# A change to a kernel

A Trainium2 kernel in raw Bass. Each change is traced through the code before it is run; then its result is given, and at the end why.

## The inputs

From the reference program:

~~~python
D_MODEL = 1024
BATCH = 1
SEQ = 512
DEPTH = 1
D_PLE = 256
HEAD_DIM = 64
ROPE_DIM = HEAD_DIM // 4
ROPE_THETA = 500000.0
N_HEADS_A = 8
N_HEADS_B = 8
WIDTH_A = N_HEADS_A * HEAD_DIM
WIDTH_B = N_HEADS_B * HEAD_DIM
N_IDX_HEADS = 8
IDX_DIM = 64
TOPK_MAX = 256
Q_BLOCK = 128
EPS = 1e-6
NEG = -1e30
SPLITS = (WIDTH_A, HEAD_DIM, HEAD_DIM, WIDTH_A,
          N_IDX_HEADS * IDX_DIM, IDX_DIM, N_IDX_HEADS,
          WIDTH_B, WIDTH_B, WIDTH_B, N_HEADS_B, WIDTH_B)
D_IN = sum(SPLITS)
ROPE_THETA_2 = 10000.0
BLOCK = 128
SWA_HEADS = 8
SWA_KV_HEADS = 2
SWA_GROUP = SWA_HEADS // SWA_KV_HEADS
WINDOW = 128
MLA_HEADS = 8
MLA_NOPE_DIM = 64
MLA_ROPE_DIM = 32
MLA_V_DIM = 64
MLA_QK_DIM = MLA_NOPE_DIM + MLA_ROPE_DIM
Q_LORA_RANK = 384
KV_LORA_RANK = 256
D_FF = -(-8 * D_MODEL // (3 * 256)) * 256
IN_WIDTH = int(sum(IN_SIZES))
IN_OFFSETS = [int(v) for v in np.cumsum(IN_SIZES)[:-1]]
_drawn_inputs = setup_inputs
def setup_inputs(seed=0):
    out = dict(first_inputs(seed))
    for name, value in second_inputs(seed + 1).items():
        if name != "x":
            out[name + "_2"] = value
    return out
def setup_inputs(seed=0):
    import zlib
    import numpy as np
    out = dict(_drawn_inputs(seed))
    spreads = {}
    factors = {'g_post': 4.427,
     'g_ple': 4.707,
     'mix_norm_g_2': 8.0,
     'swa_sinks_2': 182.463,
     'q_norm_g_2': 8.0,
     'kv_norm_g_2': 8.0,
     'ffn_norm_g_2': 5.708,
     'final_norm_g_2': 23.931}
    for name, (base, spread) in spreads.items():
        noise = np.random.default_rng([zlib.crc32(name.encode()), seed]).standard_normal(out[name].shape)
        drawn = base * np.exp(spread * noise) if base else spread * noise
        out[name] = __import__('jax').numpy.asarray(drawn.astype(out[name].dtype))
    for name, factor in factors.items():
        out[name] = (out[name] * factor).astype(out[name].dtype)
    return out
~~~

## The kernel

This version passes the check below. Parts that the changes do not touch are left out, as marked.

~~~python
from contextlib import ExitStack
import numpy as np
import concourse.bass as bass
from concourse import mybir
F32 = mybir.dt.float32
F32R = mybir.dt.float32r
BF16 = mybir.dt.bfloat16
ALU = mybir.AluOpType
ACT = mybir.ActivationFunctionType
P = 128
S = 512
NB = S // P
D = 1024
KD = D // P
DH = 64
# ... lines 16 to 22 left out
QR, KVR, MR = 384, 256, 32
MQK = DH + MR
# ... lines 25 to 28 left out
O2_Q, O2_KV, O2_QL, O2_KVL, O2_GA, O2_GB = 0, 512, 768, 1152, 1440, 2464
# ... lines 30 to 56 left out
    for n, half, freqs in (
        ("1", 8, f(500000.0) ** (-np.arange(8, dtype=f) / f(8))),
        ("2", 32, f(10000.0) ** (-np.arange(0, 64, 2, dtype=f) / f(64))),
        ("3", 16, f(10000.0) ** (-np.arange(0, 32, 2, dtype=f) / f(32))),
    ):
# ... lines 62 to 65 left out
def plan_weights():
    chunks, units = [], {}
    def unit(name, rows, per, pieces):
        first, n = len(chunks), sum(w for _, _, w in pieces)
        sizes = per if isinstance(per, list) else [per] * (rows // P // per)
        k = 0
        for size in sizes:
            off, ps = 0, []
            for arr, col, w in pieces:
                ps.append((arr, k * P, col, w, off))
                off += w
            assert size * n <= CH
            chunks.append((size, n, ps, k))
            k += size
        units[name] = (first, len(sizes), rows // P, n)
    w1, w2 = "w_in", "w_in_2"
# ... lines 82 to 91 left out
    for n, arr in (("ya", "w_branch_a"), ("yb", "w_branch_b")):
# ... lines 93 to 100 left out
    for i in range(2):
        unit(f"pg{i}", D, 4, [("w_ple_gate", 512 * i, 512)])
    unit("sq", D, 4, [(w2, O2_Q, 512)])
    unit("skv", D, 8, [(w2, O2_KV, 256)])
# ... lines 105 to 117 stand in the diff
        unit(f"f{i}", D, 4, [("w_gate_2", 256 * i, 256), ("w_up_2", 256 * i, 256)])
    unit("down", DFF, 2, [("w_down_2", 0, D)])
    return chunks, units
CHUNKS, UNITS = plan_weights()
# ... lines 122 to 132 left out
def band_keys(b):
    return max(b - 1, 0), b + 1
# ... lines 135 to 154 stand in the diff
RING = 5
LAG_R, LAG_T, LAG_HI, LAG_LO, LAG_PV = 2, 4, 4, 5, 8
def plan_banks():
    count = [0] * 8
    use = {}
    def fill(stage, banks):
        use[stage] = []
        for b in banks:
# ... lines 163 to 192 stand in the diff
    fill("norm3", [6, 7])
    fill("sq", four); fill("norm4", [6, 7]); fill("skv", four)
    fill("ql", four); fill("kvl", four)
# ... lines 196 to 206 stand in the diff
        fill(f"f{i}", four)
    fill("xr", list(range(8))); fill("down", list(range(8)))
    return use
USE = plan_banks()
def build(nc, dram, out):
    ctx = ExitStack()
    with ctx:
        def sb(name, shape, dt=F32):
            return ctx.enter_context(nc.sbuf_tensor(name, shape, dt))
        def sem(name):
            return ctx.enter_context(nc.semaphore(name))
        def place(name, offset, shape, dt=F32):
            with ExitStack() as st:
                if offset:
                    st.enter_context(nc.sbuf_tensor("below_" + name, [P, int(offset * 256)], F32))
                return st.enter_context(nc.sbuf_tensor(name, shape, dt))
# ... lines 223 to 241 left out
        aH = sb("aH", [P, KD, S], F32R)
        aL = sb("aL", [P, KD, S], F32R)
        rB = sb("rB", [P, S])
        ssum = sb("ssum", [P, S])
        sq = sb("sq", [P, 2, S])
# ... lines 247 to 270 left out
        gA, gB = place("gA", 115, [P, NB, S]), place("gB", 32, [P, NB, S])
        sgM = [place("sgM0", 123, [P, NB, S]), place("sgM1", 0, [P, NB, S])]
        spA = place("spA", 44, [P, NB, H, P], F32R)
        sg, tmp = place("sg", 16, [P, 2, S]), place("tmp", 20, [P, 2, S])
        pH, pL = place("pH", 24, [P, 2, S], F32R), place("pL", 28, [P, 2, S], F32R)
        pr = place("pr", 32, [P, 2, S])
        uH, uL = place("uH", 40, [P, KD, S], F32R), place("uL", 56, [P, KD, S], F32R)
        yA, yB = place("yA", 72, [P, KD, S]), place("yB", 88, [P, KD, S])
# ... lines 279 to 291 left out
        kvl = place("kvl", 88, [P, NB, KVR + MR])
        ckH, ckL = place("ckH", 20, [P, 2, S], F32R), place("ckL", 24, [P, 2, S], F32R)
        mk = [place(f"mk{i}", 6 * i, [P, NB, 4, MQK]) for i in range(2)]
        uq = [place(f"uq{i}", 92.5 - 80.5 * i, [P, NB, QR]) for i in range(2)]
        mvS = place("mvS", 44, [P, 2, NB, H, DH], F32R)
# ... lines 297 to 305 stand in the diff
        gfin = place("gfin", 104, [P, D])
        xr = xT[:, :, :].rearrange("p a b -> p (a b)").rearrange("p (b d) -> p b d", b=NB)
        oT, eT = yB, yA
# ... lines 309 to 331 left out
        u_mul, u_hi_ready, u_lo_ready = sem("u_mul"), sem("u_hi_ready"), sem("u_lo_ready")
# ... lines 333 to 339 left out
        sg_ready, z_ready = sem("sg_ready"), sem("z_ready")
# ... lines 341 to 357 left out
        def wait_filled(eng, stage, i):
            b, n = USE[stage][i]
            eng.wait_ge(filled[b], n + 1)
        def wait_emptied(eng, stage, i):
            b, n = USE[stage][i]
            eng.wait_ge(emptied[b], n + 1)
        def bank_of(stage, i):
            return bank[USE[stage][i][0]]
        def empties(ins, stage, i):
            ins.then_inc(emptied[USE[stage][i][0]], 1)
# ... lines 368 to 395 left out
        block = ctx.enter_context(nc.Block())
        @block.sync
        def _(sp_):
            sp_.dma_start(gv[:], dram["gains"]).then_inc(gains_landed, 16)
            xv = dram["xT"].rearrange("(k p) t -> p k t", p=P)
            def load(c):
# ... lines 402 to 406 left out
                for arr, r0, c0, w, off in ps:
                    src = dram[arr][0, r0:r0 + per * P, c0:c0 + w].rearrange("(k p) n -> p k n", p=P)
# ... lines 409 to 426 left out
            for c in range(2, len(CHUNKS)):
# ... lines 428 to 445 left out
                if c == UNITS["wo0"][0] + 1:
                    sp_.wait_ge(u_lo_ready, 16)
                    sp_.dma_start(xT[:], xv).then_inc(x_back, 16)
                if c == UNITS["m2"][0]:
                    sp_.wait_ge(u_lo_ready, 8)
                    sp_.dma_start(pr[:], dram["pT"].rearrange("(k p) t -> p k t", p=P)).then_inc(p_landed, 16)
# ... lines 452 to 458 stand in the diff
                    sp_.wait_ge(ff_lo, NF)
                    sp_.dma_start(gfin[:], dram["final_norm_g_2"].broadcast_to([P, D])).then_inc(small_landed, 16)
# ... lines 461 to 465 left out
        def _(pool):
            pool.memset(ones[:], 1.0).then_inc(ones_ready, 1)
            next_chunk = [0]
            def lo_through(c_end):
                for c in range(next_chunk[0], min(c_end + 1, len(CHUNKS))):
                    n = CHUNKS[c][0] * CHUNKS[c][1]
                    pool.wait_ge(w_hi_ready, c + 1)
                    pool.tensor_tensor(out=w_lo[:, c % 2, 0:n], in0=w_raw[:, c % 2, 0:n],
                                       in1=w_hi[:, c % 2, 0:n].bitcast(F32), op=ALU.subtract).then_inc(w_lo_ready, 1)
                    next_chunk[0] = c + 1
# ... lines 476 to 481 left out
            def lo_quarter(c, q):
                n = CHUNKS[c][0] * CHUNKS[c][1] // 4
                at = slice(q * n, q * n + n)
                if q == 0:
                    pool.wait_ge(w_hi_ready, c + 1)
                ins = pool.tensor_tensor(out=w_lo[:, c % 2, at], in0=w_raw[:, c % 2, at],
# ... lines 488 to 491 left out
            def scale_rows(name, sc_):
                a = ATT[name]
                for i in range(NU):
                    h, b = a.units[i]
                    n = (a.keys(b)[1] - a.keys(b)[0]) * P
                    pool.wait_ge(row_inv, a.index * NU + i + 1)
                    s = sc_[:, i % RING, 0:n]
# ... lines 499 to 505 stand in the diff
                        pool.wait_ge(scaled, a.index * NU + i + 1)
                        split_head(h + 2)
            def split_pair(j):
                for p, t in enumerate((qbT, kbT)):
                    pool.wait_ge(pair_hi_ready, 2 * j + p + 1)
                    pool.tensor_tensor(out=pair_lo(p, j), in0=t[:, j, :], in1=pair_hi(p, j).bitcast(F32),
                                       op=ALU.subtract).then_inc(pair_lo_ready, 1)
            def split_head(h):
                for p, (t, m_) in enumerate(((mqT, mQ), (mkT, mK))):
                    pool.wait_ge(mla_hi_ready, 2 * h + p + 1)
                    pool.tensor_tensor(out=m_[0:MQK, h % 2, 1, :], in0=t[0:MQK, h, :],
                                       in1=m_[0:MQK, h % 2, 0, :].bitcast(F32), op=ALU.subtract).then_inc(mla_lo_ready, 1)
                pool.wait_ge(mla_lo_ready, 2 * h + 2)
# ... lines 519 to 521 left out
            lo_through(UNITS["ga"][0] + 1)
# ... lines 523 to 531 stand in the diff
            lo_through(len(CHUNKS) - 1)
        @block.scalar
        def _(act):
            nxt = [0]
            def hi_through(c_end):
                for c in range(nxt[0], min(c_end + 1, len(CHUNKS))):
                    n = CHUNKS[c][0] * CHUNKS[c][1]
                    act.wait_ge(w_landed[c % 2], landed[c])
                    if c >= 2:
                        wait_used(act, c - 2)
                    act.activation(w_hi[:, c % 2, 0:n], w_raw[:, c % 2, 0:n], ACT.Copy).then_inc(w_hi_ready, 1)
                    nxt[0] = c + 1
            def ahead(unit):
                first, n, _, _ = UNITS[unit]
                hi_through(first + n)
            def evac(stage, i, dst, src=None, scale=1.0):
                wait_filled(act, stage, i)
                src = bank_of(stage, i)[:] if src is None else src
                empties(act.activation(dst, src, ACT.Copy, scale=scale), stage, i)
            def square(n, j, src):
                base = 8 * (n - 1)
# ... lines 553 to 559 left out
            def hi_half(c, q):
                n = CHUNKS[c][0] * CHUNKS[c][1] // 2
                at = slice(q * n, q * n + n)
# ... lines 563 to 569 left out
            def silu(g, j):
# ... lines 571 to 576 stand in the diff
                for i in range(NU + LAG_PV + 1):
                    if i > LAG_PV and (i - LAG_PV) % NB == 0:
                        h = (i - LAG_PV) // NB - 1
# ... lines 580 to 582 left out
                    if LAG_HI <= i < NU + LAG_HI:
# ... lines 584 to 587 left out
                        act.activation(p_views(a, u, pt, 0), t_view(a, u), ACT.Copy).then_inc(p_hi, 1)
                    if 0 <= i < NU:
# ... lines 590 to 592 left out
                        act.wait_ge(biased, a.index * NU + i + 1)
                        act.activation(s, s, ACT.Exp, bias=nbias[:, i:i + 1], scale=scale,
                                       accum_out=sums[:, i:i + 1]).then_inc(exped, 1)
# ... lines 596 to 607 stand in the diff
                for b in range(NB):
                    act.activation(st[:, b, :, 0:DH], tm_[:, b, :].rearrange("p (h d) -> p h d", h=H),
                                   ACT.Copy).then_inc(split_hi, 1)
            def twice_high(dst, src):
                for c in range(2):
                    act.activation(dst[:, :, c * DH:(c + 1) * DH], src, ACT.Copy).then_inc(split_hi, 1)
# ... lines 614 to 659 left out
            exps("fox", sp, pT, attB)
# ... lines 661 to 665 left out
            for j in range(H):
                evac("t.qa", j, qaS[:, j, :])
            hi_through(UNITS["m0"][0] + 1)
            exps("dsa", sp, pT, attA)
# ... lines 670 to 687 stand in the diff
                        act.activation(sg[:, j % 2, :], sg[:, j % 2, :], ACT.Sigmoid).then_inc(sg_ready, 1)
                        if n >= 2:
                            t = 4 * (n - 2) + j
                            if t >= 1:
                                hi_z(t - 1, y, zH, base)
                hi_z(7, y, zH, base)
# ... lines 694 to 700 stand in the diff
            for n in range(2):
                ahead(f"wo{n}")
# ... lines 703 to 769 left out
            for stage, tiles, dst, g, base in (("t.cq", 3, cqH, "q", 0), ("t.ck", 2, ckH, "kv", 3)):
                for j in range(tiles):
# ... lines 772 to 778 stand in the diff
                ahead(f"uq{i}")
                for b in range(NB):
                    evac(f"uq{i}", b, uq[i][:, b, :], src=bank_of(f"uq{i}", b)[:, 0:QR])
                ahead(f"ukv{i}")
                for b in range(NB):
                    src = bank_of(f"ukv{i}", b)[:].rearrange("p (h d) -> p h d", h=4)
# ... lines 785 to 798 stand in the diff
                wait_emptied(act, f"wp{j // 4}", j % 4)
                act.activation(aH[:, j, :], xT[:, j, :], ACT.Copy, scale=gv[:, GV["ffn"] + j:GV["ffn"] + j + 1]).then_inc(a_hi_ready, 1)
# ... lines 801 to 824 left out
        def _(dve):
            steps, ropes = [0], [0]
            def link(ins):
                steps[0] += 1
                ins.then_inc(dve_step, 1)
                dve.wait_ge(dve_step, steps[0])
            def mult(o, a, b):
                return dve.tensor_tensor(out=o, in0=a, in1=b, op=ALU.mult)
            def add_sq(n, j):
                base = 8 * (n - 1)
# ... lines 835 to 874 left out
            def evac(stage, i, dst, src=None):
                wait_filled(dve, stage, i)
                empties(dve.tensor_copy(dst, bank_of(stage, i)[:] if src is None else src), stage, i)
            def softmax(name, sc_, pt, k_bias):
                a = ATT[name]
                scale = MQK ** -0.5 if name == "mla" else DH ** -0.5
                for i in range(NU + LAG_LO):
# ... lines 882 to 899 left out
                    if 0 <= i < NU:
# ... lines 901 to 904 left out
                        else:
                            dve.tensor_scalar(nbias[:, i:i + 1], mx[:, i:i + 1], -scale, None,
                                              ALU.mult).then_inc(biased, 1)
                    if i >= LAG_LO:
                        u = i - LAG_LO
                        dve.wait_ge(p_hi, a.index * NU + u + 1)
# ... lines 911 to 913 left out
                    if name == "fox" and i in PAIR_HI_AT:
# ... lines 915 to 923 stand in the diff
            def split_pair(j):
# ... lines 925 to 929 left out
            def split_head(h):
                if h >= 2:
                    wait_filled(dve, "mla.l", NB * (h - 1) - 1)
                for t, m_ in ((mqT, mQ), (mkT, mK)):
                    dve.tensor_copy(m_[0:MQK, h % 2, 0, :], t[0:MQK, h, :]).then_inc(mla_hi_ready, 1)
            splits = [0]
            def split_low(tm_, st):
                for b in range(NB):
                    splits[0] += 1
                    dve.wait_ge(split_hi, splits[0])
                    dve.tensor_tensor(out=st[:, b, :, DH:P], in0=tm_[:, b, :].rearrange("p (h d) -> p h d", h=H),
                                      in1=st[:, b, :, 0:DH].bitcast(F32), op=ALU.subtract).then_inc(split_lo, 1)
            def twice_low(dst, hi, src):
                splits[0] += 2
                dve.wait_ge(split_hi, splits[0])
# ... lines 945 to 957 stand in the diff
                    link(mult(y[1][:, t, :], sg[:, q % 2, :], y[1][:, t, :]))
                    dve.tensor_tensor(out=y[0][:, t, :], in0=y[0][:, t, :], in1=y[1][:, t, :],
                                      op=ALU.add).then_inc(z_ready, 1)
                def low(t):
                    dve.wait_ge(u_hi_ready, 2 * base + 8 + t + 1)
# ... lines 963 to 969 stand in the diff
                    if 1 <= q <= 16:
                        prod(q - 1)
                    if q >= 10:
                        low(q - 10)
# ... lines 974 to 1024 left out
            for b in range(1, NB):
                lo, hi = span[b]
                ins = dve.tensor_tensor(out=sc[:, hi - P:hi], in0=sc[:, hi - P:hi], in1=tab("causal")[:, 3 * P:4 * P],
# ... lines 1028 to 1066 left out
                    lambda h, b: tab("causal")[:, 3 * P:4 * P] if b == 0 else sc[:, span[b][0]:span[b][1]])
            dve.wait_ge(*att_done("fox"))
# ... lines 1069 to 1075 stand in the diff
                        dve.wait_ge(u_lo_ready, i - 1)
                    dve.wait_ge(gate_ready, i + 1)
                    mult(tmp[:, i % 2, :], att[:, i % 4, :], g[:, i % 4, :]).then_inc(u_mul, 1)
                if i >= 1:
# ... lines 1080 to 1086 stand in the diff
                                  op=ALU.subtract).then_inc(p_lo_ready, 1)
            def residual(n, gname, after, gnext):
# ... lines 1089 to 1151 left out
            dve.wait_ge(*att_done("swa"))
            wait_emptied(dve, "swa.t", NU - 1)
            for i in range(2):
                for b in range(NB):
# ... lines 1156 to 1190 stand in the diff
                    wait_filled(dve, f"wp{j // 4}", j % 4)
                    empties(dve.tensor_tensor(out=xT[:, j, :], in0=bank_of(f"wp{j // 4}", j % 4)[:], in1=xT[:, j, :],
# ... lines 1193 to 1219 left out
            for step in range(NB + 1):
                if step < NB:
                    for half in range(2):
# ... lines 1223 to 1226 left out
                        ins = dve.tensor_tensor(out=part, in0=bank_of("down", i)[:], in1=part, op=ALU.add)
# ... lines 1228 to 1235 left out
        def _(pe):
# ... lines 1237 to 1243 left out
            def gemm(unit, in_hi, in_lo, token_major, in_ready=None, between=None, k_first=0, by_rows=False):
                first, n_chunks, _, _ = UNITS[unit]
                for c in range(first, first + n_chunks):
                    if c != first + n_chunks - 1 or by_rows:
                        for k in range(CHUNKS[c][0]):
                            if between and CHUNKS[c][3] + k == UNITS[unit][2] - 1:
                                between()
                            for j in range(4):
                                part(unit, c, j, in_hi, in_lo, token_major, in_ready, k_first, k, k + 1)
                    else:
                        for j in range(4):
                            part(unit, c, j, in_hi, in_lo, token_major, in_ready, k_first, 0, CHUNKS[c][0])
            def part(unit, c, j, in_hi, in_lo, token_major, in_ready, k_first, k0, k1):
                first, n_chunks, total, n = UNITS[unit]
# ... lines 1258 to 1263 left out
                wh, wl = w_view(w_hi, c), w_view(w_lo, c)
                for k in range(k0, k1):
# ... lines 1266 to 1272 stand in the diff
                        pairs = ((ah[:, tok], wh[:, k, :]), (ah[:, tok], wl[:, k, :]), (al[:, tok], wh[:, k, :]))
                    else:
# ... lines 1275 to 1299 left out
            def side(name, at, to):
                units = SIDE[name]
                steps = [(u, *s) for u, groups in zip(units, (((0, 1), (2, 3)), (range(NB),))) for s in side_steps(u, groups)]
                for u, c, j, k in steps[at:to]:
# ... lines 1304 to 1311 stand in the diff
                        k0, k1 = a.keys(b)
                        if b == 0 and name == "fox":
# ... lines 1314 to 1319 left out
                            ins = pe.matmul(o, q, k, start=(m == 0), stop=(m == len(pairs) - 1))
                        if name == "fox":
# ... lines 1322 to 1329 stand in the diff
                        k0, k1 = a.keys(b)
                        pe.wait_ge(scaled, a.index * NU + u + 1)
                        o = open_bank(name + ".t", u)
                        for at, kb in enumerate(p_order(a, h, b)):
                            src = sc_[:, u % RING, (kb - k0) * P:(kb - k0 + 1) * P]
                            ins = pe.transpose(o[:, at * P:(at + 1) * P], src, ident[:])
                        fills(ins, name + ".t", u)
                    if i >= LAG_PV + NB - 1 and (i - LAG_PV + 1) % NB < 2:
                        h, half = (i - LAG_PV + 1) // NB - 1, (i - LAG_PV + 1) % NB
# ... lines 1339 to 1345 left out
                        for kb in ((0, 3), (1, 2))[half]:
                            q0, q1 = a.queries(kb)
                            cols = slice(q0 * P, q1 * P)
                            at = p_place(a, h, kb, q0)
                            for m, (vp, pp) in enumerate(((0, 0), (0, 1), (1, 0))):
                                probs = pt[:, pp, at:at + q1 - q0, :].rearrange("p k q -> p (k q)")
                                ins = pe.matmul(o[:, cols], values(h, kb, vp), probs,
                                                start=(kb == 0 and m == 0), stop=(kb == 2 and m == 2),
# ... lines 1354 to 1361 stand in the diff
                def wait(kk):
                    pe.wait_ge(a_hi_ready, 8 * n + kk + 1)
                    pe.wait_ge(a_lo_ready, 8 * n + kk + 1)
                return wait
            def u_from(stage, n):
                def wait(kk):
                    if stage:
                        wait_emptied(pe, stage, n + kk)
                    else:
                        pe.wait_ge(u_lo_ready, n + kk + 1)
                return wait
# ... lines 1373 to 1401 left out
                ins = pe.matmul(o[0:H, :], lf[:, 3, jb * H:(jb + 1) * H], tab("cum")[:, (3 - jb) * P:(3 - jb) * P + S],
                                start=(jb == 0), stop=(jb == NB - 1))
# ... lines 1404 to 1409 stand in the diff
            for k in range(CHUNKS[first][0]):
                for j in range(NB):
                    part("gb", first, j, aH, aL, False, None, 0, k, k + 1)
            for j in range(H):
                if j == 0:
                    pe.wait_ge(split_lo, 2 * NB + 6)
# ... lines 1416 to 1421 stand in the diff
                      lambda h, kb, m: vaS[:, m, kb, :], sp, pT)
            for n, u in enumerate(("ya0", "ya1", "yb0", "yb1")):
# ... lines 1424 to 1442 left out
            for j in range(H):
                turn_tile("t.sq", j, lambda b: sp2[:, b, j, :].bitcast(F32))
# ... lines 1445 to 1453 stand in the diff
            for j in range(H):
                wait_emptied(pe, "t.sq", j)
# ... lines 1456 to 1459 left out
            def turn_mq(i):
                pe.wait_ge(roped, 6 + 2 * NB + i)
                for j in range(4):
                    turn_tile(f"t.mq{i}", j, lambda b: uq[i][:, b, j * MQK:(j + 1) * MQK], rows=MQK)
            def turn_mk(i):
                pe.wait_ge(kr_copied, 2)
                pe.wait_ge(mk_ready, 4 * i + 4)
                for j in range(4):
# ... lines 1468 to 1479 stand in the diff
                q, k = mQ[0:MQK, h % 2], mK[0:MQK, h % 2]
# ... lines 1481 to 1492 stand in the diff
                gemm(f"f{f}", aH, aL, False)
            for i in range(8):
                b, half = i // 2, i % 2
# ... lines 1496 to 1499 left out
            first, n_chunks, _, _ = UNITS["down"]
            for c in range(first, first + n_chunks):
# ... lines 1502 to 1505 left out
                per = CHUNKS[c][0]
                for i in range(8):
                    b, half = i // 2, i % 2
# ... lines 1509 to 1511 left out
                    for k in range(per):
                        kk = (c - first) * per + k
# ... lines 1514 to 1523 left out
def kernel(**inputs):
# ... lines 1525 to 1535 left out
    dram = {n: nc.dram_tensor(f"in_{n}", a.shape, mybir.dt.from_np(a.dtype), kind="ExternalInput").ap()
# ... lines 1537 to 1541 left out
~~~

## The check

Each version is built for the chip and then run in the instruction-level simulator with its race detector on. The run must end, and the outputs must be finite and agree with the reference within bounds. A version can fail by a data race, a semaphore race, a deadlock, NaN or inf, wrong values, a read of memory that it has not written, or a refusal by the build. The simulator fills memory that was never written with NaN and refuses most reads of bytes that still belong to an earlier tile. The race detector takes semaphore waits and drains, with what follows from them, as order. Queue order serves between TensorE's matmuls and transposes, except in the row-tile case below; on another engine it does not order a compute instruction's write after an earlier compute instruction's read, whatever the distance. It also counts as data races, when nothing orders them, two engines on one PSUM bank and 32-partition quadrant, reads included; two matmuls from different row tiles of one tiling mode into one bank and quadrant; and two Pool instructions in which different Q7 cores both read or both write the same 16 partitions, the cores being counted from each operand's start partition. A wait on an engine's compute instruction covers its earlier compute instructions. Most reads of SBUF or PSUM bytes last written under another tensor's name are refused, padding included.

## Change 1, to the kernel above

~~~diff
--- before.py
+++ after.py
@@ -105,13 +105,15 @@
     unit("ql", D, 4, [(w2, O2_QL, QR)])
     unit("kvl", D, 4, [(w2, O2_KVL, KVR + MR)])
     for i in range(2):
+        unit(f"n{i}", D, 4, [(w2, O2_GA + 512 * i, 512)])
+    for i in range(2):
         unit(f"uq{i}", QR, 3, [("w_uq_2", 384 * i, 384)])
         unit(f"ukv{i}", KVR, 2, [("w_ukv_2", 512 * i, 512)])
-    for n, arr in (("za", "w_o_swa_2"), ("zb", "w_o_mla_2")):
-        for i in range(2):
+    for i in range(2, 4):
+        unit(f"n{i}", D, 4, [(w2, O2_GA + 512 * i, 512)])
+    for i in range(2):
+        for n, arr in (("za", "w_o_swa_2"), ("zb", "w_o_mla_2")):
             unit(f"{n}{i}", WA, 4, [(arr, 512 * i, 512)])
-    for i in range(4):
-        unit(f"n{i}", D, 4, [(w2, O2_GA + 512 * i, 512)])
     for i in range(2):
         unit(f"wp{i}", D, 4, [("w_out_2", 512 * i, 512)])
     for i in range(DFF // 256):
@@ -135,20 +137,22 @@
 ATT = {n: Attn(n, i, k) for i, (n, k) in enumerate((("fox", causal_keys), ("dsa", causal_keys),
                                                     ("swa", band_keys), ("mla", causal_keys)))}
 NU = NB * H
-SIDE = {"fox": ("ga", "qa"), "dsa": ("m0", "m1")}
+SIDE = {"fox": ("ga", "qa"), "dsa": ("m0", "m1"), "swa": ("n0", "n1"), "mla": ("n2", "n3")}
 def side_steps(unit, groups):
     first, n, _, _ = UNITS[unit]
     return [(c, j, k) for tiles in groups for c in range(first, first + n) for j in tiles
             for k in range(CHUNKS[c][0])]
-SIDE_FIRST, SIDE_ALL, SIDE_FROM = 8, 32, 2
-SIDE_TAIL, SIDE_NEXT = 29, 38
-SIDE_HI, SIDE_LO = (20, 27), (20, 27)
-def side_count(i):
-    done = SIDE_FIRST + min(SIDE_ALL - SIDE_FIRST, max(0, i - SIDE_FROM + 1))
-    return done + 2 * max(0, i - SIDE_TAIL + 1)
-def side_end(tile):
+SIDE_ALL, SIDE_FROM, SIDE_NEXT = 32, 2, 38
+SIDE_FIRST = {"fox": 8, "dsa": 8, "swa": 8, "mla": 16}
+SIDE_TAIL = {"fox": (29, 2), "dsa": (29, 2), "swa": (29, 2), "mla": (22, 1)}
+SIDE_SPLIT = {"fox": (20, 27), "dsa": (20, 27), "swa": (20, 27), "mla": (12, 19)}
+def side_count(name, i):
+    first, (start, per) = SIDE_FIRST[name], SIDE_TAIL[name]
+    done = first + min(SIDE_ALL - first, max(0, i - SIDE_FROM + 1))
+    return done + per * max(0, i - start + 1)
+def side_end(name, tile):
     step = 12 + 4 * (tile % 2) + 16 * (tile // 2)
-    return next(i for i in range(NU + 9) if side_count(i) >= step)
+    return next(i for i in range(NU + 9) if side_count(name, i) >= step)
 PAIR_HI_AT, PAIR_LO_AT = {1: 1, 5: 2, 13: 3}, {0: 1, 3: 2, 11: 3}
 ROUNDS_FIRST, ROUNDS_NEXT = 10, 3
 PT_W = NB * (NB + 1)
@@ -163,30 +167,28 @@
             use[stage].append((b, count[b]))
             count[b] += 1
     four = [0, 1, 2, 3]
-    def attention(name, side=False):
+    def attention(name):
         a = ATT[name]
         use[name + ".l"], use[name + ".t"], use[name + ".o"] = [], [], []
         for i in range(NU):
-            for stage, b in ((".l", (4, 5)[i % 2] if side else (4, 5, 2)[i % 3]), (".t", (6, 7, 3)[i % 3])):
+            for stage, b in ((".l", (4, 5)[i % 2]), (".t", (6, 7, 3)[i % 3])):
                 use[name + stage].append((b, count[b]))
                 count[b] += 1
         for h in range(H):
-            b = 0 if side else h % 2
-            use[name + ".o"].append((b, count[b]))
-            count[b] += 1
-        if side:
-            fill(SIDE[name][0], [1, 2, 1, 2])
-            fill(SIDE[name][1], [1, 2, 4, 5])
+            use[name + ".o"].append((0, count[0]))
+            count[0] += 1
+        fill(SIDE[name][0], [1, 2, 1, 2])
+        fill(SIDE[name][1], [1, 2, 4, 5])
     fill("qi", four); fill("norm1", [6, 7]); fill("sm", four)
     fill("qb", four)
     fill("t.qi", [4, 5, 6, 7] * 2); fill("t.ki", [4, 5])
     fill("idx", [4 + i % 4 for i in range(24)])
     fill("t.ka", [4, 5]); fill("cum", [6])
     fill("kb", four); fill("vb", four)
-    attention("fox", True)
+    attention("fox")
     fill("gb", four)
     fill("t.qa", [6, 7, 4, 5] * 2)
-    attention("dsa", True)
+    attention("dsa")
     for n in ("ya0", "ya1", "yb0", "yb1", "m2", "m3", "wo0", "wo1", "e0"):
         fill(n, four)
     fill("norm2", [6, 7]); fill("e1", four); fill("pg0", four); fill("pg1", four)
@@ -196,11 +198,12 @@
     fill("t.sq", [4, 5, 6, 7] * 2); fill("t.sk", [4, 5, 6, 7])
     fill("t.cq", [4, 5, 6]); fill("t.ck", [7, 4])
     attention("swa")
-    fill("uq0", four); fill("ukv0", four); fill("t.mq0", [4, 5, 6, 7])
-    fill("uq1", four); fill("t.mk0", [4, 5, 6, 7])
-    fill("ukv1", four); fill("t.mq1", [4, 5, 6, 7]); fill("t.mk1", [4, 5, 6, 7])
+    for i in range(2):
+        fill(f"uq{i}", four); fill(f"ukv{i}", [4, 5, 6, 7])
+    fill("t.mq0", [4, 5, 6, 7]); fill("t.mk0", [0, 3, 4, 5])
+    fill("t.mq1", [6, 7, 0, 3]); fill("t.mk1", [4, 5, 6, 7])
     attention("mla")
-    for n in ("za0", "za1", "zb0", "zb1", "n0", "n1", "n2", "n3", "wp0", "wp1"):
+    for n in ("za0", "zb0", "za1", "zb1", "wp0", "wp1"):
         fill(n, four)
     fill("f0", four); fill("norm5", [6, 7])
     for i in range(1, DFF // 256):
@@ -297,9 +300,15 @@
         mqT, mkT = place("mqT", 60, [P, H, S]), place("mkT", 76, [P, H, S])
         mQ, mK = place("mQ", 28, [P, 2, 2, S], F32R), place("mK", 36, [P, 2, 2, S], F32R)
         oB = place("oB", 20, [P, NB, S])
-        sg2 = place("sg2", 16, [P, 2, S])
+        sgN0, sgN1, sgN3 = place("sgN0", 115, [P, NB, S]), place("sgN1", 123, [P, NB, S]), place("sgN3", 28, [P, NB, S])
+        sgN2 = place("sgN2", 110.5, [P, S])
+        gates2 = ([sgN0[:, j, :] for j in range(NB)] + [sgN1[:, j, :] for j in range(NB)]
+                  + [sq[:, 0, :], sq[:, 1, :], ssum[:], sgN2[:]] + [sgN3[:, j, :] for j in range(NB)])
+        gates1 = [t[:, j, :] for t in sgM for j in range(NB)]
         uH2, uL2 = place("uH2", 40, [P, KD, S], F32R), place("uL2", 56, [P, KD, S], F32R)
-        yA2, yB2 = place("yA2", 72, [P, KD, S]), place("yB2", 88, [P, KD, S])
+        yA2, yB2 = place("yA2", 72, [P, KD, S]), place("yB2", 88, [P, 2, S])
+        zH2, zL2 = place("zH2", 92, [P, NB, S], F32R), place("zL2", 100, [P, NB, S], F32R)
+        z_hi, z_lo = ([t[:, j, :] for t in pair for j in range(NB)] for pair in ((zH2, uH2), (zL2, uL2)))
         NF = DFF // P
         fH, fL = place("fH", 16, [P, NF, S], F32R), place("fL", 60, [P, NF, S], F32R)
         fg, fu = place("fg", 104, [P, 2, S]), place("fu", 108, [P, 2, S])
@@ -452,7 +461,7 @@
                 if c == UNITS["skv"][0]:
                     sp_.wait_ge(x_new, 16)
                     sp_.dma_start(x_dram, xT[:].rearrange("p k t -> p (k t)")).then_inc(x_stored, 16)
-                if c == UNITS["n0"][0]:
+                if c == UNITS["za0"][0]:
                     wait_emptied(sp_, "mla.o", H - 1)
                     sp_.dma_start(xT[:].rearrange("p k t -> p (k t)"), x_dram).then_inc(x_back, 16)
                 if c == UNITS["down"][0] + 4:
@@ -499,7 +508,7 @@
                     pool.tensor_scalar(s, s, rsum[:, i:i + 1], 1.0, ALU.mult, ALU.mult).then_inc(scaled, 1)
                     if name == "fox" and i in PAIR_LO_AT:
                         split_pair(PAIR_LO_AT[i])
-                    for n, at in enumerate(SIDE_LO if name in SIDE else ()):
+                    for n, at in enumerate(SIDE_SPLIT[name]):
                         if at <= i < at + 4:
                             lo_quarter(UNITS[SIDE[name][1]][0] + n, i - at)
                     if name == "mla" and b == NB - 1 and h + 2 < H:
@@ -523,9 +532,9 @@
             scale_rows("fox", sp)
             lo_through(UNITS["m0"][0] + 1)
             scale_rows("dsa", sp)
-            lo_through(UNITS["kvl"][0] + UNITS["kvl"][1])
+            lo_through(UNITS["n0"][0] + 1)
             scale_rows("swa", sc2)
-            lo_through(UNITS["ukv1"][0] + UNITS["ukv1"][1])
+            lo_through(UNITS["n2"][0] + 1)
             for h in range(2):
                 split_head(h)
             scale_rows("mla", sc2)
@@ -571,6 +580,10 @@
                 wait_emptied(act, ("ga", "gb")[g], j)
                 t = (gA, gB)[g][:, j, :]
                 act.activation(t, t, ACT.Silu).then_inc(gate_ready, 1)
+            def gate_sigmoid(block, q):
+                wait_emptied(act, ("m", "n")[block - 1] + str(q // NB), q % NB)
+                t = (gates1, gates2)[block - 1][q]
+                act.activation(t, t, ACT.Sigmoid).then_inc(sg_ready, 1)
             def exps(name, sc_, pt, att):
                 a = ATT[name]
                 scale = MQK ** -0.5 if name == "mla" else DH ** -0.5
@@ -596,12 +609,14 @@
                         if name == "swa":
                             act.activation(rsum[:, i:i + 1], snk[:, 0, h:h + 1], ACT.Exp,
                                            bias=nbias[:, i:i + 1]).then_inc(sinked, 1)
-                    for n, at in enumerate(SIDE_HI if name in SIDE else ()):
+                    for n, at in enumerate(SIDE_SPLIT[name]):
                         if at <= i < at + 2:
                             hi_half(UNITS[SIDE[name][1]][0] + n, i - at)
                     if name == "dsa" and i > NU:
                         silu((i - NU - 1) // NB, (i - NU - 1) % NB)
-                    if name in SIDE and SIDE_NEXT <= i < SIDE_NEXT + 2:
+                    if name == "mla" and i > NU:
+                        gate_sigmoid(2, i - NU - 1)
+                    if SIDE_NEXT <= i < SIDE_NEXT + 2:
                         hi_half(UNITS[SIDE[name][1]][0] + 2, i - SIDE_NEXT)
             def split_high(tm_, st, n_roped):
                 act.wait_ge(roped, n_roped)
@@ -670,18 +685,17 @@
             for i in range(8):
                 act.wait_ge(u_mul, i + 1)
                 act.activation(uH[:, i, :], tmp[:, i % 2, :], ACT.Copy).then_inc(u_hi_ready, 1)
-            ahead("ya0")
-            def mix(first, names, y, zH, sg, base, early):
-                for q in range(4 * len(early)):
-                    wait_emptied(act, f"{names[2]}{q // 4}", q % 4)
-                    t = early[q // 4][:, q % 4, :]
-                    act.activation(t, t, ACT.Sigmoid).then_inc(sg_ready, 1)
+                if i == 3:
+                    ahead("ya0")
+            def mix(names, y, zH, sg, base):
+                for q in range(8):
+                    gate_sigmoid(1, q)
                 for n, (u, t) in enumerate(((names[0] + "0", y[0]), (names[0] + "1", y[0]),
                                             (names[1] + "0", y[1]), (names[1] + "1", y[1]))):
                     ahead(u)
                     for j in range(NB):
                         evac(u, j, t[:, 4 * (n % 2) + j, :])
-                for n in range(len(early), 4):
+                for n in range(2, 4):
                     ahead(f"{names[2]}{n}")
                     for j in range(NB):
                         wait_emptied(act, f"{names[2]}{n}", j)
@@ -694,7 +708,7 @@
             def hi_z(t, y, zH, base):
                 act.wait_ge(z_ready, base + t + 1)
                 act.activation(zH[:, t, :], y[0][:, t, :], ACT.Copy).then_inc(u_hi_ready, 1)
-            mix(None, ("ya", "yb", "m"), (yA, yB), uH, sg, 0, sgM)
+            mix(("ya", "yb", "m"), (yA, yB), uH, sg, 0)
             for j in range(2):
                 act.wait_ge(p_landed, 16)
                 act.activation(pH[:, j, :], pr[:, j, :], ACT.Copy).then_inc(p_hi_ready, 1)
@@ -772,7 +786,7 @@
                     wait_filled(act, stage, j)
                     act.activation(dst[:, j, :], bank_of(stage, j)[:], ACT.Copy,
                                    scale=gv[:, GV[g] + j:GV[g] + j + 1]).then_inc(c_hi_ready, 1)
-            hi_through(UNITS["kvl"][0] + UNITS["kvl"][1])
+            hi_through(UNITS["n0"][0] + 1)
             exps("swa", sc2, pT2, oA)
             wait_emptied(act, "swa.t", NU - 1)
             for i in range(2):
@@ -785,14 +799,28 @@
                     wait_filled(act, f"ukv{i}", b)
                     act.activation(mk[i][:, b, :, 0:DH], src[:, :, 0:DH], ACT.Copy).then_inc(mk_ready, 1)
                     act.activation(mvS[:, 0, b, 4 * i:4 * i + 4, :], src[:, :, DH:2 * DH], ACT.Copy).then_inc(split_hi, 1)
-            wait_emptied(act, "t.mk1", 3)
-            hi_through(UNITS["ukv1"][0] + UNITS["ukv1"][1])
+            hi_through(UNITS["n2"][0] + 1)
+            for i in range(2):
+                for j in range(4):
+                    evac(f"t.mk{i}", j, mkT[0:MQK, 4 * i + j, :], src=bank_of(f"t.mk{i}", j)[0:MQK, :])
+            wait_emptied(act, "t.mq1", 3)
             exps("mla", sc2, pT2, oB)
             for i in range(8):
                 o = (oA, oB)[i // 4]
                 act.wait_ge(*att_done("swa" if i < 4 else "mla"))
                 act.activation(uH2[:, i, :], o[:, i % 4, :], ACT.Copy).then_inc(u_hi_ready, 1)
-            mix(None, ("za", "zb", "n"), (yA2, yB2), uH2, sg2, 8, ())
+                if i == 3:
+                    ahead("za0")
+            for q in range(8, 16):
+                gate_sigmoid(2, q)
+            ahead("zb0")
+            for t in range(KD):
+                if t in (3, 7):
+                    ahead(f"za{t // 4}" if t == 3 else "zb1")
+                if t == 4:
+                    ahead("zb1")
+                act.wait_ge(z_ready, 8 + t + 1)
+                act.activation(z_hi[t], yA2[:, t, :], ACT.Copy).then_inc(u_hi_ready, 1)
             for j in range(KD):
                 if j % 4 == 0:
                     ahead(f"wp{j // 4}")
@@ -915,9 +943,10 @@
                         split_pair(PAIR_HI_AT[i])
                     if name == "mla" and i < NU and i % NB == NB - 1 and i // NB + 2 < H:
                         split_head(i // NB + 2)
-                    for j in range(NB if name in SIDE else 0):
-                        if i == side_end(j) + 1:
-                            gate_tile(SIDE[name][0], j, (gA if name == "fox" else sgM[0])[:, j, :])
+                    for j in range(NB):
+                        if i == side_end(name, j) + 1:
+                            gate_tile(SIDE[name][0], j, {"fox": gA[:, j, :], "dsa": gates1[j], "swa": gates2[j],
+                                                         "mla": gates2[2 * NB + j]}[name])
             def gate_tile(unit, j, dst):
                 wait_filled(dve, unit, j)
                 empties(mult(dst, bank_of(unit, j)[:], rB[:]), unit, j)
@@ -945,13 +974,12 @@
                 for c in range(2):
                     dve.tensor_tensor(out=dst[:, :, c * DH:(c + 1) * DH], in0=src,
                                       in1=hi[:, :, c * DH:(c + 1) * DH].bitcast(F32), op=ALU.subtract).then_inc(split_lo, 1)
-            def mix(names, y, zH, zL, sg, base, early):
+            def mix(names, y, zH, zL, sg, base):
                 def prod(q):
                     dve.wait_ge(sg_ready, 2 * base + q + 1)
                     if q < 8:
                         wait_emptied(dve, f"{names[0]}{q // 4}", q % 4)
-                        gate = early[q // 4][:, q % 4, :] if q // 4 < len(early) else sg[:, q % 2, :]
-                        link(mult(y[0][:, q, :], gate, y[0][:, q, :]))
+                        link(mult(y[0][:, q, :], gates1[q], y[0][:, q, :]))
                         return
                     t = q - 8
                     wait_emptied(dve, f"{names[1]}{t // 4}", t % 4)
@@ -963,7 +991,7 @@
                     dve.tensor_tensor(out=zL[:, t, :], in0=y[0][:, t, :], in1=zH[:, t, :].bitcast(F32),
                                       op=ALU.subtract).then_inc(u_lo_ready, 1)
                 for q in range(18):
-                    if 4 * len(early) <= q < 16:
+                    if 8 <= q < 16:
                         n, j = q // 4, q % 4
                         wait_filled(dve, f"{names[2]}{n}", j)
                         empties(mult(sg[:, q % 2, :], bank_of(f"{names[2]}{n}", j)[:], rB[:]), f"{names[2]}{n}", j)
@@ -1069,7 +1097,7 @@
             dve.wait_ge(*att_done("dsa"))
             for i in range(9):
                 if i >= 5:
-                    gate_tile("m1", i - 5, sgM[1][:, i - 5, :])
+                    gate_tile("m1", i - 5, gates1[NB + i - 5])
                 if i < 8:
                     att, g = ((attA, gA), (attB, gB))[i // 4]
                     if i >= 2:
@@ -1080,7 +1108,7 @@
                     dve.wait_ge(u_hi_ready, i)
                     dve.tensor_tensor(out=uL[:, i - 1, :], in0=tmp[:, (i - 1) % 2, :],
                                       in1=uH[:, i - 1, :].bitcast(F32), op=ALU.subtract).then_inc(u_lo_ready, 1)
-            mix(("ya", "yb", "m"), (yA, yB), uH, uL, sg, 0, sgM)
+            mix(("ya", "yb", "m"), (yA, yB), uH, uL, sg, 0)
             for j in range(2):
                 dve.wait_ge(p_hi_ready, j + 1)
                 dve.tensor_tensor(out=pL[:, j, :], in0=pr[:, j, :], in1=pH[:, j, :].bitcast(F32),
@@ -1156,35 +1184,57 @@
                     kr = kvl[:, b, KVR:KVR + MR].rearrange("p (o d) -> p o d", o=1).broadcast_to([P, 4, MR])
                     ins = dve.tensor_copy(mk[i][:, b, :, DH:MQK], kr)
                 ins.then_inc(kr_copied, 1)
+            for j in range(NB):
+                gate_tile("n1", j, gates2[NB + j])
             for i in range(2):
                 for b in range(NB):
                     wait_emptied(dve, f"uq{i}", b)
                 uq4 = uq[i][:, :, :].rearrange("p b (h d) -> p b h d", h=4)
                 rope_blocks(uq4[:, :, :, DH:MQK], 4, 16, "3", rp3)
-                if i == 1:
-                    for j in range(4):
-                        evac("t.mk0", j, mkT[0:MQK, j, :], src=bank_of("t.mk0", j)[0:MQK, :])
-                    wait_emptied(dve, "t.mk0", 3)
-                    for h in range(2):
-                        split_head(h)
                 for b in range(NB):
                     splits[0] += 1
                     dve.wait_ge(split_hi, splits[0])
                     src = bank_of(f"ukv{i}", b)[:].rearrange("p (h d) -> p h d", h=4)
                     empties(dve.tensor_tensor(out=mvS[:, 1, b, 4 * i:4 * i + 4, :], in0=src[:, :, DH:2 * DH],
                                               in1=mvS[:, 0, b, 4 * i:4 * i + 4, :].bitcast(F32), op=ALU.subtract), f"ukv{i}", b)
+            for i in range(2):
                 for j in range(4):
                     evac(f"t.mq{i}", j, mqT[0:MQK, 4 * i + j, :], src=bank_of(f"t.mq{i}", j)[0:MQK, :])
-            for j in range(4):
-                evac("t.mk1", j, mkT[0:MQK, 4 + j, :], src=bank_of("t.mk1", j)[0:MQK, :])
+                if i == 0:
+                    wait_emptied(dve, "t.mq0", 3)
+                    wait_emptied(dve, "t.mk0", 3)
+                    for h in range(2):
+                        split_head(h)
             wait_emptied(dve, "t.mk1", 3)
             softmax("mla", sc2, pT2, lambda h, b: tab("causal")[:, (3 - b) * P:4 * P])
             for i in range(8):
+                if i >= 4:
+                    gate_tile("n3", i - 4, gates2[3 * NB + i - 4])
                 o = (oA, oB)[i // 4]
                 dve.wait_ge(u_hi_ready, 16 + i + 1)
                 dve.tensor_tensor(out=uL2[:, i, :], in0=o[:, i % 4, :], in1=uH2[:, i, :].bitcast(F32),
                                   op=ALU.subtract).then_inc(u_lo_ready, 1)
-            mix(("za", "zb", "n"), (yA2, yB2), uH2, uL2, sg2, 8, ())
+            def low_z(t):
+                dve.wait_ge(u_hi_ready, 24 + t + 1)
+                dve.tensor_tensor(out=z_lo[t], in0=yA2[:, t, :], in1=z_hi[t].bitcast(F32),
+                                  op=ALU.subtract).then_inc(u_lo_ready, 1)
+            for half in range(2):
+                for j in range(NB):
+                    t = NB * half + j
+                    dve.wait_ge(sg_ready, 16 + t + 1)
+                    wait_filled(dve, f"za{half}", j)
+                    empties(mult(yA2[:, t, :], bank_of(f"za{half}", j)[:], gates2[t]), f"za{half}", j)
+                for j in range(NB):
+                    t = NB * half + j
+                    dve.wait_ge(sg_ready, 24 + t + 1)
+                    wait_filled(dve, f"zb{half}", j)
+                    empties(mult(yB2[:, t % 2, :], bank_of(f"zb{half}", j)[:], gates2[8 + t]), f"zb{half}", j)
+                    wait_emptied(dve, f"zb{half}", j)
+                    dve.tensor_tensor(out=yA2[:, t, :], in0=yA2[:, t, :], in1=yB2[:, t % 2, :],
+                                      op=ALU.add).then_inc(z_ready, 1)
+                    if j >= 1:
+                        low_z(t - 1)
+                low_z(NB * half + NB - 1)
             dve.wait_ge(x_back, 32)
             for j in range(9):
                 if j < 8:
@@ -1266,7 +1316,10 @@
                     kk = CHUNKS[c][3] + k
                     if in_ready and j == 0:
                         in_ready(kk)
-                    ah, al = in_hi[:, k_first + kk, :], in_lo[:, k_first + kk, :]
+                    if isinstance(in_hi, list):
+                        ah, al = in_hi[kk], in_lo[kk]
+                    else:
+                        ah, al = in_hi[:, k_first + kk, :], in_lo[:, k_first + kk, :]
                     if token_major:
                         tok = slice(j * P, (j + 1) * P)
                         o = out_b[:, 0:n]
@@ -1304,8 +1357,6 @@
                     part(u, c, j, aH, aL, u == "qa", None, 0, k, k + 1)
             def attention(name, scores, values, sc_, pt, v_stage=None):
                 a = ATT[name]
-                if name in SIDE:
-                    side(name, 0, SIDE_FIRST)
                 for i in range(NU + LAG_PV + 1):
                     if i < NU:
                         h, b = a.units[i]
@@ -1322,8 +1373,7 @@
                             ins = pe.matmul(o[:, b * P:(b + 1) * P], ident16[:], diag16[:], start=False, stop=True,
                                             skip_group_check=True)
                         fills(ins, name + ".l", i)
-                    if name in SIDE:
-                        side(name, side_count(i - 1), side_count(i))
+                    side(name, side_count(name, i - 1), side_count(name, i))
                     if LAG_T <= i < NU + LAG_T:
                         u = i - LAG_T
                         h, b = a.units[u]
@@ -1354,8 +1404,7 @@
                                                 skip_group_check=True)
                         if half == 1:
                             fills(ins, name + ".o", h)
-                if name in SIDE:
-                    side(name, side_count(NU + LAG_PV), 2 * SIDE_ALL)
+                side(name, side_count(name, NU + LAG_PV), 2 * SIDE_ALL)
             def stacked(q, k):
                 return lambda h, qs_, ks_: ((q(h)[:, qs_], k(h, 0)[:, ks_]), (q(h)[:, qs_], k(h, 1)[:, ks_]))
             def a_ready(n):
@@ -1404,6 +1453,7 @@
             fills(ins, "cum", 0)
             gemm("kb", aH, aL, False)
             gemm("vb", aH, aL, True)
+            side("fox", 0, SIDE_FIRST["fox"])
             attention("fox", stacked(lambda h: fQ[:, h % 2, :], lambda h, m: fK[:, h % 2, m, :]),
                       lambda h, kb, m: vbS[:, m, kb, (h // 2) * P:(h // 2 + 1) * P], sp, pT, "vb")
             first = UNITS["gb"][0]
@@ -1416,6 +1466,7 @@
                 turn_tile("t.qa", j, lambda b: spA[:, b, j, :].bitcast(F32))
                 if j % 2:
                     part("gb", first + 1, j // 2, aH, aL, False, None, 0, 0, CHUNKS[first + 1][0])
+            side("dsa", 0, SIDE_FIRST["dsa"])
             for j in range(H):
                 wait_emptied(pe, "t.qa", j)
             attention("dsa", stacked(lambda h: qaS[:, h, :], lambda h, m: kaS[:, m, :]),
@@ -1445,9 +1496,11 @@
             pe.wait_ge(split_lo, 3 * NB + 10)
             for j in range(4):
                 turn_tile("t.sk", j, lambda b: kd2[:, j // 2, j % 2, b, :].bitcast(F32))
+            side("swa", 0, 4)
             pe.wait_ge(ql_scaled, 4)
             for j in range(3):
                 turn_tile("t.cq", j, lambda b: ql[:, b, j * P:(j + 1) * P])
+            side("swa", 4, SIDE_FIRST["swa"])
             pe.wait_ge(ql_scaled, 8)
             for j in range(2):
                 turn_tile("t.ck", j, lambda b: kvl[:, b, j * P:(j + 1) * P])
@@ -1468,12 +1521,13 @@
                     turn_tile(f"t.mk{i}", j, lambda b: mk[i][:, b, j, :], rows=MQK)
             gemm("uq0", cqH, cqL, True, u_from("t.cq", 0))
             gemm("ukv0", ckH, ckL, True, u_from("t.ck", 0))
-            turn_mq(0)
             gemm("uq1", cqH, cqL, True)
-            turn_mk(0)
             gemm("ukv1", ckH, ckL, True)
-            turn_mq(1)
-            turn_mk(1)
+            for i in range(2):
+                turn_mq(i)
+                side("mla", 8 * i, 8 * i + 4)
+                turn_mk(i)
+                side("mla", 8 * i + 4, 8 * i + 8)
             for j in range(4):
                 wait_emptied(pe, "t.mk1", j)
             def mla_scores(h, qs_, ks_):
@@ -1481,12 +1535,10 @@
                 return ((q[:, 0, qs_], k[:, 0, ks_]), (q[:, 0, qs_], k[:, 1, ks_]), (q[:, 1, qs_], k[:, 0, ks_]))
             attention("mla", mla_scores,
                       lambda h, kb, m: mvS[:, m, kb, 2 * (h // 2):2 * (h // 2) + 2, :].rearrange("p h d -> p (h d)"), sc2, pT2, "ukv1")
-            for n, u in enumerate(("za0", "za1", "zb0", "zb1")):
-                gemm(u, uH2, uL2, False, u_from(None, 16 + 4 * (n // 2)), k_first=4 * (n // 2))
-            for n in range(4):
-                gemm(f"n{n}", aH, aL, False)
+            for n, u in enumerate(("za0", "zb0", "za1", "zb1")):
+                gemm(u, uH2, uL2, False, u_from(None, 16 + 4 * (n % 2)), k_first=4 * (n % 2))
             for n in range(2):
-                gemm(f"wp{n}", uH2, uL2, False, u_from(None, 24))
+                gemm(f"wp{n}", z_hi, z_lo, False, u_from(None, 24))
             gemm("f0", aH, aL, False, a_ready(3), lambda: norm(5), by_rows=True)
             spread(5)
             for f in range(1, DFF // 256):
~~~

### Trace

1. Hunks in order.
- Weight order: n0, n1 follow kvl; uq/ukv next; then n2, n3, za0, zb0, za1, zb1, wp.
- Side tables: swa and mla gain side units, with per-name counts.
- Banks: every `.l` uses 4,5 and every `.o` uses 0; ukv moves to 4..7; the t.mq/t.mk banks change.
- Buffers: gates sgN0, sgN1, sgN3, sgN2, sq, ssum; yB2 becomes two tiles; zH2 and zL2 are new.
- Sync: the x reload moves from n0 to za0.
- Pool: new split points and `lo_through` ends.
- ACT: `gate_sigmoid`, t.mk evacuations, and a z loop in place of `mix`.
- DVE: gate tiles, split-head order, za/zb products.
- PE: list operands, side calls, gemm order.

2. Chunk reuse inside swa. `side_count("swa", i)` is 8 at i=1, 24 at i=17, 32 at i=25. n0 runs tiles (0,1) over both chunks, then (2,3), so chunk 0 is free after step 24 and chunk 1 after 32. Splits at 20 and 27 come later. For mla the count is 16 at i=0, 24 at i=9, 32 at i=17; splits at 12 and 19. These are consistent.

3. mla tail: 33 at i=22, 41 at i=30. Step 40 is n3 tile 2, in bank 4. Does it enter while logits hold that bank? The logits use bank 4 at i=30, issued just before. `fill(SIDE...)` counts n3 after all 16 logit uses, so opening waits for unit 30 to be emptied. DVE needs ring slot 0, whose unit 25 was transposed at PE i=29. PE stalls here without a cycle. Tile 3 opens at step 44, i=34, after the last bank-5 logits at i=31.

4. Gate tiles. mla `side_end` gives i=0,0,13,17, hence DVE trips 1,1,14,18. Tiles 2,3 reuse banks 1,2 after tiles 0,1 are emptied. swa gives 5,9,21,25. Every trip is under 37.

5. Start of swa: `side("swa", 0, 4)` and `(4, 8)` touch only n0 chunk 0. ACT's printed `hi_through(UNITS["n0"][0] + 1)` comes after the t.cq/t.ck copies, which wait for PE. Chunk 0 must be rounded earlier. `ahead(unit)` reaches one chunk past its unit, so an `ahead("kvl")` would do it; that call's lines are left out. The removed `hi_through(kvl first + n)` had that same reach.

6. Start of mla: PE issues uq0, ukv0, uq1, ukv1, mq0, mk0, mq1, mk1, with n2 steps between. Bank 4 is used by ukv0, ukv1, mq0.0, mk0.2, mk1.0; bank 0 by uq0, uq1, mk0.0, mq1.2, then `.o`. The plan lists the same order. ACT converts n2 through chunk 1 before evacuating t.mk; it needs uq1 and ukv1 used, which PE issued earlier. DVE's mq0 evacuation does not depend on ACT's mk1. No cycle.

7. ACT now writes mkT and DVE still writes mqT. The first heads are covered by `wait_emptied(dve, "t.mq0", 3)` and `wait_emptied(dve, "t.mk0", 3)`. Afterwards DVE waits only for t.mk1.3. Are heads 6 and 7 of mqT, from banks 0 and 3, covered? Bank 3 serves `.t` unit 2 and bank 0 serves `.o` head 0, and PE opens each only after the mq1 increment. Head 6 is split at i=19, long after DVE consumed results of both. Ordered. mkT ends at 92 KiB and overlaps kvl; turn_mk waits `kr_copied, 2`, so the kvl reads precede ACT's writes.

8. Gate storage: sgN3 28..36 lies over mQ. `gate_tile("n3", ...)` waits for an n3 bank that PE fills after all scores. sgN2 is 110.5..112.5, sgN0/sgN1 115..131. sq and ssum serve until the zb products; norm5 squares come after wp. The placements of sc2, pT2 and oA are left out.

9. Signals: block 1 ends sg_ready at 16. ACT issues n0,n1 at mla trips 33..40, reaching 24, then n2,n3, reaching 32. DVE waits 16+t+1 and 24+t+1, matching `gates2[t]` and `gates2[8 + t]`. u_hi_ready: u is 17..24, z is 25..32. z_ready is 9..16.

10. z storage: zH2 92..100, zL2 100..108; `z_hi[4..7]` are uH2[:, 0..3]. Could ACT overwrite uH2[:, 0] before za1 reads it? z 4 needs the zb1 tile filled, and PE issues zb1 after za1, with matmuls completing in order. The same holds for uL2. zb1 itself reads tiles 4..7.

11. yB2: the write at t reuses slot t-2. After the add of t-2, DVE waits on the emptied signal of t-1, its own later instruction, which covers that add. The add at t follows `wait_emptied(dve, f"zb{half}", j)`. The same-engine hazards close.

12. ACT weights in the z loop: `ahead("zb0")` rounds za1 after za0 is used. At t=3 the call does nothing. At t=4 `ahead("zb1")` rounds zb1 and the first wp0 chunk, the latter needing za1 used. za1 needs the zb0 banks emptied; DVE's half 0 ends with low_z(3), which needs ACT's z 3, already issued. No cycle.

13. Sync: at c = za0, `wait_emptied(sp_, "mla.o", H - 1)`. ACT's `hi_half` of n3+2 = za0 runs at trips 38,39, but the last o copy is at trip 40. If `load(c)` stood after this wait, ACT would wait for za0 and Sync for ACT: deadlock. If it stands before, only zb0 is held, and ACT needs zb0 after `exps`. The position of `load(c)` is in left-out lines. The old `wo0 + 1` trigger is compatible with both. The printed lines establish no cycle.

14. The earlier reload: mla.o's last emptying follows PE's last pT2 read. mk and uq are consumed before that. oA is still unread at that time, so it must lie outside xT; its placement is not printed.

15. List operands: each entry is a [P, 512] F32R tile sliced as before; wp waits `u_lo_ready` 24+kk+1, the order in which low_z increments.

16. Weighing: counts, banks and reuse agree everywhere printed. The riskiest new access is the z overwrite of uH2, closed by the zb1 fill. The remaining danger is a deadlock at za0 through the load position, or at n0 chunk 0. The forecast is a pass.

Verdict before the run: it passes the check (chance of passing: 66 in 100).

### Result

The version passed the check.

## Why change 1 passed

A near version failed with a data race:

~~~text
RaceCondition: Single-core race (core 0)
READ(uH2) without proper synchronization with prior op WRITE(uH2) which is Activation instruction #708, but this READ is only synchronized with Activation instructions through #707.
Prior Instruction I-2518 : ACT Activation wait:S[z_ready]>=9 out=[dt.float32r@uH2_set:[[4096, 128], [1, 512]]] in=[dt.float32@yA2_set:[[4096, 128], [1, 512]], 0, 1, 0] func=ActivationFunctionType.Copy  update:S[u_hi_ready]++1
[cut]
~~~

From that version to this one (the hunks that bear on the fault; one other is left out):

~~~diff
--- before.py
+++ after.py
@@ -307,5 +307,7 @@
         gates1 = [t[:, j, :] for t in sgM for j in range(NB)]
         uH2, uL2 = place("uH2", 40, [P, KD, S], F32R), place("uL2", 56, [P, KD, S], F32R)
-        yA2, yB2 = place("yA2", 72, [P, KD, S]), place("yB2", 88, [P, KD, S])
+        yA2, yB2 = place("yA2", 72, [P, KD, S]), place("yB2", 88, [P, 2, S])
+        zH2, zL2 = place("zH2", 92, [P, NB, S], F32R), place("zL2", 100, [P, NB, S], F32R)
+        z_hi, z_lo = ([t[:, j, :] for t in pair for j in range(NB)] for pair in ((zH2, uH2), (zL2, uL2)))
         NF = DFF // P
         fH, fL = place("fH", 16, [P, NF, S], F32R), place("fL", 60, [P, NF, S], F32R)
@@ -818,5 +820,6 @@
                 if t == 4:
                     ahead("zb1")
-                hi_z(t, (yA2, yB2), uH2, 8)
+                act.wait_ge(z_ready, 8 + t + 1)
+                act.activation(z_hi[t], yA2[:, t, :], ACT.Copy).then_inc(u_hi_ready, 1)
             for j in range(KD):
                 if j % 4 == 0:
@@ -1214,5 +1217,5 @@
             def low_z(t):
                 dve.wait_ge(u_hi_ready, 24 + t + 1)
-                dve.tensor_tensor(out=uL2[:, t, :], in0=yA2[:, t, :], in1=uH2[:, t, :].bitcast(F32),
+                dve.tensor_tensor(out=z_lo[t], in0=yA2[:, t, :], in1=z_hi[t].bitcast(F32),
                                   op=ALU.subtract).then_inc(u_lo_ready, 1)
             for half in range(2):
@@ -1314,5 +1317,8 @@
                     if in_ready and j == 0:
                         in_ready(kk)
-                    ah, al = in_hi[:, k_first + kk, :], in_lo[:, k_first + kk, :]
+                    if isinstance(in_hi, list):
+                        ah, al = in_hi[kk], in_lo[kk]
+                    else:
+                        ah, al = in_hi[:, k_first + kk, :], in_lo[:, k_first + kk, :]
                     if token_major:
                         tok = slice(j * P, (j + 1) * P)
@@ -1533,5 +1539,5 @@
                 gemm(u, uH2, uL2, False, u_from(None, 16 + 4 * (n % 2)), k_first=4 * (n % 2))
             for n in range(2):
-                gemm(f"wp{n}", uH2, uL2, False, u_from(None, 24))
+                gemm(f"wp{n}", z_hi, z_lo, False, u_from(None, 24))
             gemm("f0", aH, aL, False, a_ready(3), lambda: norm(5), by_rows=True)
             spread(5)
~~~

The delicate place is high/low storage for z while the second mix still reads u. PE now issues `za0`, `zb0`, `za1`, `zb1`, and DVE produces z 0 to 3 as the tiles of `zb0` fill. `za1` still has to read `uH2[:, 0..3]` and `uL2[:, 0..3]`, and its `u_from(None, 16 + 4 * (n % 2))` waits only for the u values.

The near version wrote z 0 into `uH2[:, 0, :]`. Its message names that write: `wait:S[z_ready]>=9`, the first z. The unordered read is likely `za1`'s matmul, since `wp0` waits for the z count in `u_lo_ready`. `za1` could also have multiplied z in place of u (values not run).

Here `z_hi` and `z_lo` put z 0 to 3 in `zH2` and `zL2`, and only z 4 to 7 in `uH2[:, 0..3]` and `uL2[:, 0..3]`. z 4 follows `wait_filled(dve, f"zb{half}", j)` for `zb1`. `zb1` is issued after `za1` and reads tiles 4 to 7. The rule comes from the code's buffer lifetimes; the Trainium skill's TensorE page adds that MATMULs complete in program order.

The kernel before the change issued both `za` and `zb` pairs before any z existed; z came only as the tiles of `n2` and `n3` filled, and those units read `aH` and `aL`.

On a chip. No chip run of this version is shown, and a pass in the simulator leaves that open.

The trace in hindsight. The forecast was right. Step 10 decided it: it asks the near version's question for z 4 and closes it with the `zb1` fill after `za1`.

Step 7 is false in "long after DVE consumed results of both". The head outputs are handled in ACT's `exps`, head 0 at trip 12; those copy lines are left out. The order closes anyway: ACT runs `wait_emptied(act, "t.mq1", 3)` before `exps("mla", ...)`, and DVE waits on `p_hi` before splitting head 6 at trip 19.

Steps 5, 13 and 14 rested on left-out lines. The pass settles their doubts for this checker: `n0` chunk 0 is rounded in time, the `za0` load does not deadlock, and the x reload does not race with `oA`.

To carry over. When GEMMs are interleaved so that results appear before the last GEMM has read its input, check for each output slice laid over that input that the write waits, directly or through another engine, on the last matmul that reads it or on a matmul issued after that one, for the high and the low part alike.
